# Re-expressed synchronisation of the MoE expert loop: waits at the start of each trip on the vector and tensor engines, and the weight-ring handshake of the overflow windows

A Trainium2 kernel in raw Bass, reviewed for correctness before it was run.

## The reference

~~~python
import jax, jax.numpy as jnp
from jax import lax
import numpy as np
D_MODEL = 1024
BATCH = 1
SEQ = 256
DEPTH = 2
CHUNK = 64
LOOKBACK_CHUNKS = 8
BAND = (LOOKBACK_CHUNKS + 1) * CHUNK
N_MIXERS = 2
N_HEADS = 16
HEAD_DIM = D_MODEL // N_HEADS
MAX_REL = 128
N_REL = 2 * MAX_REL + 1
SSM_GROUP = 16
SSM_GROUPS = D_MODEL // SSM_GROUP
SSM_STATE = 64
DT_MIN = 1e-3
DT_MAX = 1e-1
N_EXPERT_GROUPS = 4
EXPERTS_PER_GROUP = 8
N_EXPERTS = N_EXPERT_GROUPS * EXPERTS_PER_GROUP
TOP_K = 2
D_EXPERT = D_MODEL // 4
RMS_EPS = 1e-6
NEG_BIG = -1e30
kernel_name = "interleaved_chunkattn_s5_hiermoe"
def rms_norm(x, g):
    x32 = x.astype(jnp.float32)
    y = x32 * lax.rsqrt(jnp.mean(x32 * x32, axis=-1, keepdims=True) + RMS_EPS)
    return (y * g.astype(jnp.float32)).astype(x.dtype)
def chunked_rel_attention(h, w_qkv, w_o, rel_bias):
    b, s, _ = h.shape
    nc = s // CHUNK
    q, k, v = jnp.split(h @ w_qkv, 3, axis=-1)
    q = q.reshape(b, nc, CHUNK, N_HEADS, HEAD_DIM)
    pad = ((0, 0), (LOOKBACK_CHUNKS * CHUNK, 0), (0, 0))
    def gather_band(t):
        t = jnp.pad(t, pad).reshape(b, nc + LOOKBACK_CHUNKS, CHUNK, N_HEADS, HEAD_DIM)
        return jnp.concatenate([t[:, j:j + nc] for j in range(LOOKBACK_CHUNKS + 1)], axis=2)
    kb, vb = gather_band(k), gather_band(v)
    scores = jnp.einsum('bcqhd,bckhd->bhcqk', q, kb).astype(jnp.float32) * (HEAD_DIM ** -0.5)
    q_pos = LOOKBACK_CHUNKS * CHUNK + jnp.arange(CHUNK)
    dist = q_pos[:, None] - jnp.arange(BAND)[None, :]
    rel_idx = jnp.clip(dist, -MAX_REL, MAX_REL) + MAX_REL
    bias = rel_bias[:, rel_idx].astype(jnp.float32)
    key_chunk = jnp.arange(nc)[:, None] - LOOKBACK_CHUNKS + jnp.arange(BAND)[None, :] // CHUNK
    valid = key_chunk >= 0
    scores = jnp.where(valid[None, None, :, None, :], scores + bias[None, :, None], NEG_BIG)
    p = jax.nn.softmax(scores, axis=-1).astype(vb.dtype)
    o = jnp.einsum('bhcqk,bckhd->bcqhd', p, vb).reshape(b, s, D_MODEL)
    return o @ w_o
def _complex_affine_combine(e1, e2):
    a1r, a1i, b1r, b1i = e1
    a2r, a2i, b2r, b2i = e2
    ar = a2r * a1r - a2i * a1i
    ai = a2r * a1i + a2i * a1r
    br = a2r * b1r - a2i * b1i + b2r
    bi = a2r * b1i + a2i * b1r + b2i
    return (ar, ai, br, bi)
def s5_mixer(h, lambda_re, lambda_im, log_step, b_re, b_im, c_re, c_im, d_skip, w_out):
    bsz, s, _ = h.shape
    h32 = h.astype(jnp.float32)
    u = h32.reshape(bsz, s, SSM_GROUPS, SSM_GROUP)
    lam_re = jnp.minimum(lambda_re.astype(jnp.float32), -1e-4)
    lam_im = lambda_im.astype(jnp.float32)
    step = jnp.exp(log_step.astype(jnp.float32))[:, None]
    decay = jnp.exp(lam_re * step)
    ang = lam_im * step
    abar_re = decay * jnp.cos(ang)
    abar_im = decay * jnp.sin(ang)
    denom = lam_re * lam_re + lam_im * lam_im
    num_re = abar_re - 1.0
    f_re = ((num_re * lam_re + abar_im * lam_im) / denom)[..., None]
    f_im = ((abar_im * lam_re - num_re * lam_im) / denom)[..., None]
    br = b_re.astype(jnp.float32)
    bi = b_im.astype(jnp.float32)
    bbar_re = f_re * br - f_im * bi
    bbar_im = f_re * bi + f_im * br
    bu_re = jnp.einsum('blgc,gpc->blgp', u, bbar_re)
    bu_im = jnp.einsum('blgc,gpc->blgp', u, bbar_im)
    a_re = jnp.broadcast_to(abar_re, bu_re.shape)
    a_im = jnp.broadcast_to(abar_im, bu_im.shape)
    _, _, x_re, x_im = lax.associative_scan(_complex_affine_combine, (a_re, a_im, bu_re, bu_im), axis=1)
    y = (jnp.einsum('blgp,gcp->blgc', x_re, c_re.astype(jnp.float32))
         - jnp.einsum('blgp,gcp->blgc', x_im, c_im.astype(jnp.float32)))
    y = y.reshape(bsz, s, D_MODEL) + d_skip.astype(jnp.float32) * h32
    y = jax.nn.gelu(y).astype(h.dtype)
    a, g = jnp.split(y @ w_out, 2, axis=-1)
    return a * jax.nn.sigmoid(g)
def hierarchical_moe(h, w_group_router, b_group_router, w_expert_router, b_expert_router,
                     w_gate, w_up, w_down):
    bsz, s, d = h.shape
    t = h.reshape(-1, d)
    group_logits = (t @ w_group_router).astype(jnp.float32) + b_group_router.astype(jnp.float32)
    group_prob = jax.nn.softmax(group_logits, axis=-1)
    g_prob, g_idx = lax.top_k(group_prob, 1)
    exp_logits = (jnp.einsum('td,gde->tge', t, w_expert_router).astype(jnp.float32)
                  + b_expert_router.astype(jnp.float32))
    sel_logits = jnp.take_along_axis(exp_logits, g_idx[:, :, None], axis=1)[:, 0]
    top_logits, e_idx = lax.top_k(sel_logits, TOP_K)
    e_w = jax.nn.softmax(top_logits, axis=-1) * g_prob
    global_idx = g_idx * EXPERTS_PER_GROUP + e_idx
    gates = jnp.sum(jax.nn.one_hot(global_idx, N_EXPERTS, dtype=jnp.float32) * e_w[..., None], axis=1)
    out = jnp.zeros(t.shape, jnp.float32)
    for e in range(N_EXPERTS):
        hid = jax.nn.silu(t @ w_gate[e]) * (t @ w_up[e])
        out = out + gates[:, e:e + 1] * (hid @ w_down[e]).astype(jnp.float32)
    return out.astype(h.dtype).reshape(bsz, s, d)
def setup_inputs(seed: int = 0) -> dict:
    key = jax.random.key(seed)
    ks = jax.random.split(key, 24)
    n_attn = (DEPTH + 1) // 2
    n_ssm = DEPTH // 2
    D, F = D_MODEL, D_EXPERT
    nrm = jax.random.normal
    f32 = jnp.float32
    log_step = jax.random.uniform(ks[5], (n_ssm, SSM_GROUPS), f32,
                                  float(np.log(DT_MIN)), float(np.log(DT_MAX)))
    lam_im_base = jnp.pi * jnp.arange(SSM_STATE, dtype=f32)
    return {
        "x": nrm(ks[0], (BATCH, SEQ, D), f32),
        "norm_mix": 1.0 + 0.02 * nrm(ks[1], (DEPTH, D), f32),
        "norm_ffn": 1.0 + 0.02 * nrm(ks[2], (DEPTH, D), f32),
        "norm_final": 1.0 + 0.02 * nrm(ks[3], (D,), f32),
        "attn_w_qkv": nrm(ks[4], (n_attn, D, 3 * D), f32) * D ** -0.5,
        "attn_w_o": nrm(ks[6], (n_attn, D, D), f32) * D ** -0.5,
        "attn_rel_bias": 0.1 * nrm(ks[7], (n_attn, N_HEADS, N_REL), f32),
        "ssm_lambda_re": -0.5 + 0.01 * nrm(ks[8], (n_ssm, SSM_GROUPS, SSM_STATE), f32),
        "ssm_lambda_im": lam_im_base + 0.01 * nrm(ks[9], (n_ssm, SSM_GROUPS, SSM_STATE), f32),
        "ssm_log_step": log_step,
        "ssm_b_re": nrm(ks[10], (n_ssm, SSM_GROUPS, SSM_STATE, SSM_GROUP), f32) * (2 * SSM_GROUP) ** -0.5,
        "ssm_b_im": nrm(ks[11], (n_ssm, SSM_GROUPS, SSM_STATE, SSM_GROUP), f32) * (2 * SSM_GROUP) ** -0.5,
        "ssm_c_re": nrm(ks[12], (n_ssm, SSM_GROUPS, SSM_GROUP, SSM_STATE), f32) * SSM_STATE ** -0.5,
        "ssm_c_im": nrm(ks[13], (n_ssm, SSM_GROUPS, SSM_GROUP, SSM_STATE), f32) * SSM_STATE ** -0.5,
        "ssm_d": nrm(ks[14], (n_ssm, D), f32),
        "ssm_w_out": nrm(ks[15], (n_ssm, D, 2 * D), f32) * D ** -0.5,
        "moe_w_group_router": nrm(ks[16], (DEPTH, D, N_EXPERT_GROUPS), f32) * D ** -0.5,
        "moe_b_group_router": 0.01 * nrm(ks[17], (DEPTH, N_EXPERT_GROUPS), f32),
        "moe_w_expert_router": nrm(ks[18], (DEPTH, N_EXPERT_GROUPS, D, EXPERTS_PER_GROUP), f32) * D ** -0.5,
        "moe_b_expert_router": 0.01 * nrm(ks[19], (DEPTH, N_EXPERT_GROUPS, EXPERTS_PER_GROUP), f32),
        "moe_w_gate": nrm(ks[20], (DEPTH, N_EXPERTS, D, F), f32) * D ** -0.5,
        "moe_w_up": nrm(ks[21], (DEPTH, N_EXPERTS, D, F), f32) * D ** -0.5,
        "moe_w_down": nrm(ks[22], (DEPTH, N_EXPERTS, F, D), f32) * F ** -0.5,
    }
def reference(x, norm_mix, norm_ffn, norm_final, attn_w_qkv, attn_w_o, attn_rel_bias,
              ssm_lambda_re, ssm_lambda_im, ssm_log_step, ssm_b_re, ssm_b_im, ssm_c_re, ssm_c_im,
              ssm_d, ssm_w_out, moe_w_group_router, moe_b_group_router, moe_w_expert_router,
              moe_b_expert_router, moe_w_gate, moe_w_up, moe_w_down):
    h = x
    for i in range(DEPTH):
        j = i // N_MIXERS
        hn = rms_norm(h, norm_mix[i])
        if i % N_MIXERS == 0:
            mix = chunked_rel_attention(hn, attn_w_qkv[j], attn_w_o[j], attn_rel_bias[j])
        else:
            mix = s5_mixer(hn, ssm_lambda_re[j], ssm_lambda_im[j], ssm_log_step[j],
                           ssm_b_re[j], ssm_b_im[j], ssm_c_re[j], ssm_c_im[j],
                           ssm_d[j], ssm_w_out[j])
        h = h + mix
        hn = rms_norm(h, norm_ffn[i])
        h = h + hierarchical_moe(hn, moe_w_group_router[i], moe_b_group_router[i],
                                 moe_w_expert_router[i], moe_b_expert_router[i],
                                 moe_w_gate[i], moe_w_up[i], moe_w_down[i])
    return rms_norm(h, norm_final)
_drawn_inputs = setup_inputs
def setup_inputs(seed=0):
    import zlib
    import numpy as np
    out = dict(_drawn_inputs(seed))
    spreads = {}
    factors = {}
    for name, (base, spread) in spreads.items():
        noise = np.random.default_rng([zlib.crc32(name.encode()), seed]).standard_normal(out[name].shape)
        drawn = base * np.exp(spread * noise) if base else spread * noise
        out[name] = __import__('jax').numpy.asarray(drawn.astype(out[name].dtype))
    for name, factor in factors.items():
        out[name] = (out[name] * factor).astype(out[name].dtype)
    return out
~~~

## The kernel before

This version passed the check below.

Parts that the change does not touch are left out, as marked.

~~~python
from contextlib import ExitStack
import numpy as np
import concourse.bass as bass
from concourse import mybir
F32 = mybir.dt.float32
F32R = mybir.dt.float32r
I32 = mybir.dt.int32
ALU = mybir.AluOpType
ACT = mybir.ActivationFunctionType
AX = mybir.AxisListType
P = 128
D = 1024
T = 256
TT = T // P
KT = D // P
H, HD = 16, 64
HP = H // 2
CH = 64
MAXREL = 128
NREL = 2 * MAXREL + 1
G, GC, NS = 64, 16, 64
ST = G * NS // P
NCH = T // CH
EG, EPG = 4, 8
E = EG * EPG
F = D // 4
FT = F // P
CAP = 64
WINDOWS = T // CAP
QUAD = 4
QS = QUAD * CAP
NQ = E // QUAD
NR = EG + E
EPS = 1e-6
NEG = -1e30
RING = 4
SLOT = 3 * D * F // P
REV = 2 * T - 1 - P
QCOL = 3 * D // RING
WCOL = D // RING
VCOL = 256
def trunk_program(nc, a, out):
    ctx = ExitStack()
    with ctx:
# ... lines 45 to 51 left out
        def sem(name):
            return ctx.enter_context(nc.semaphore(name))
# ... lines 54 to 99 left out
        yh = at("yh", [P, 2, D], 6144, F32R)
        yl = at("yl", [P, 2, D], 8192, F32R)
        pick = at("pick", [P, TT, QUAD, CAP], 10240, F32R)
        pickT = at("pickT", [P, 2, T], 10752, F32R)
        sg = at("sg", [P, 2, F], 11264)
        hid = at("hid", [P, 2, F], 11776)
        hidT = at("hidT", [P, 2, FT, P], 12288)
        gq = at("gq", [P, TT, QUAD], 12800)
        gslot = at("gslot", [P, 2], 12816)
        cosT = at("cosT", [P, ST, CH], 0 + 2048)
        sinT = at("sinT", [P, ST, CH], 4096)
        decayT = at("decayT", [P, 4, 4, 2, CH], 6144)
        tb = at("tb", [P, 4, 512], 8192)
        db = at("db", [P, 2, 512], 10240)
        zb = at("zb", [P, 2, 512], 11264)
        qb = at("qb", [P, 4, 512], 12288)
        yT = at("yT", [P, KT, T], 0)
        sc = at("sc", [P, 16, ST], 14336)
        dtmp = tb[:, 0, :]
        sig = at("sig", [P, 2, WCOL], 4096)
        assert arena + 4 * 14848 <= nc.sbuf_usable_end, (arena, nc.sbuf_usable_end)
        ps = ctx.enter_context(nc.psum_tensor("ps", [P, 8, 512], F32))
        rev_dram = nc.dram_tensor("rev_bias", (H, REV), F32).ap()
        x_loaded, small_loaded = sem("x_loaded"), sem("small_loaded")
        braw_loaded, craw_loaded = sem("braw_loaded"), sem("craw_loaded")
        rb_loaded, rev_ready, rev_stored, bias_loaded = (sem(n) for n in ("rb_loaded", "rev_ready", "rev_stored", "bias_loaded"))
        normw_loaded = sem("normw_loaded")
        const_ready, pool_chain = sem("const_ready"), sem("pool_chain")
        dve_chain = sem("dve_chain")
        slot_full = [sem(f"slot_full{s}") for s in range(RING)]
        slot_free = [sem(f"slot_free{s}") for s in range(RING)]
        ms_ready, rms_ready, xn_ready = sem("ms_ready"), sem("rms_ready"), sem("xn_ready")
        xh_ready, xl_ready = sem("xh_ready"), sem("xl_ready")
        tr_done, tr_evac = sem("tr_done"), sem("tr_evac")
        qkv_done, qkv_evac = sem("qkv_done"), sem("qkv_evac")
        step_ready, step_exp, ang_ready, ang_sin = (sem(n) for n in ("step_ready", "step_exp", "ang_ready", "ang_sin"))
        par_ready, par_turned, c_turned, b_ready, b_turned, prep_done = (
            sem(n) for n in ("par_ready", "par_turned", "c_turned", "b_ready", "b_turned", "prep_done"))
        s_done, nmax_ready, exp_done, p_ready, pt_done, pt_evac_a = (
            sem(n) for n in ("s_done", "nmax_ready", "exp_done", "p_ready", "pt_done", "pt_evac_a"))
        o_done, o_evac = sem("o_done"), sem("o_evac")
        proj_done, proj_added = sem("proj_done"), sem("proj_added")
        logit_done, sel_ready, rank_done = (sem(n) for n in ("logit_done", "sel_ready", "rank_done"))
        glog_ready, gexp_done, e2_ready, e2_done = (sem(n) for n in ("glog_ready", "gexp_done", "e2_ready", "e2_done"))
        count_ready = sem("count_ready")
        bu_done, bu_used, q_ready, q_used, y_done, y_used, gelu_in, gelu_done = (
            sem(n) for n in ("bu_done", "bu_used", "q_ready", "q_used", "y_done", "y_used", "gelu_in", "gelu_done"))
        glu_done, sig_done, glu_added = sem("glu_done"), sem("sig_done"), sem("glu_added")
        out_stored = sem("out_stored")
        xnT_free = sem("xnT_free")
        class MoeSems:
            def __init__(self, tag):
                for n in ("pick_ready", "gath_done", "xg_evac", "turn_done", "pt_evac", "gslot_ready", "gu_done",
                          "silu_done", "hid_ready", "hT_done", "hT_evac", "down_done", "yh_done", "yl_done",
                          "comb_done", "x_added", "chain", "window"):
                    self.__dict__[n] = sem(f"{n}_{tag}")
                self.full = None
                self.tag = tag
        main = [MoeSems(f"l{i}") for i in range(2)]
        more = [MoeSems(f"more{i}") for i in range(2)]
        for i in range(2):
            more[i].full = [sem(f"more_full{i}_{s}") for s in range(RING)]
        def full_before(layer):
            return 32 + layer * (NQ * 48 + 32)
        def start_of(S):
            return None
        block = ctx.enter_context(nc.Block())
        class Chain:
            def __init__(self, eng, s, start=0):
                self.eng, self.s, self.start, self.n = eng, s, start, 0
            def __call__(self, ins):
                self.n += 1
                ins.then_inc(self.s, 1)
                self.eng.wait_ge(self.s, self.start + self.n)
        @block.sync
        def _(sp):
            sp.dma_start(x[:], a["x"][0].rearrange("(t p) d -> p t d", p=P)).then_inc(x_loaded, 16)
            wqkv = a["attn_w_qkv"][0].rearrange("(k p) n -> p k n", p=P)
            wo = a["attn_w_o"][0].rearrange("(k p) n -> p k n", p=P)
            wout = a["ssm_w_out"][0].rearrange("(k p) n -> p k n", p=P)
            for s in range(RING):
                sp.dma_start(ring[:, s, :].rearrange("p (k n) -> p k n", k=KT),
                             wqkv[:, :, s * QCOL:(s + 1) * QCOL]).then_inc(slot_full[s], 16)
            for s in range(RING):
                sp.wait_ge(slot_free[s], 1)
                sp.dma_start(ring[:, s, 0:KT * WCOL].rearrange("p (k n) -> p k n", k=KT),
                             wo[:, :, s * WCOL:(s + 1) * WCOL]).then_inc(slot_full[s], 16)
            def expert(layer, e, s, full):
                r = E * layer + e
                sl = ring[:, s, :]
                wg = a["moe_w_gate"].rearrange("l e (p c) f -> p (l e) (c f)", p=P)
                wu = a["moe_w_up"].rearrange("l e (p c) f -> p (l e) (c f)", p=P)
                wd = a["moe_w_down"].rearrange("l e (p j) d -> p (l e) (j d)", p=P)
                n = D * F // P
                for i, w in enumerate((wg, wu, wd)):
                    src = w[:, bass.ds(r, 1), :].rearrange("p o n -> p (o n)")
                    sp.dma_start(sl[:, i * n:(i + 1) * n], src).then_inc(full[s], 16)
            def experts(layer):
                S = main[layer]
                for s in range(QUAD):
                    sp.wait_ge(slot_free[s], 2 + layer)
                    expert(layer, s, s, slot_full)
                with sp.Fori(1, NQ) as it:
                    for s in range(QUAD):
                        sp.wait_ge(S.down_done, 2 * it - 1 + s // 2)
                        expert(layer, QUAD * it + s, s, slot_full)
                sp.wait_ge(count_ready, layer + 1)
                most = sp.value_load(count_i[0:1, layer:layer + 1], min_val=0, max_val=T)
                R = more[layer]
                with sp.If(most > CAP):
                    sp.wait_ge(S.down_done, 2 * NQ)
                    with sp.Fori(0, WINDOWS - 1) as w:
                        with sp.Fori(0, NQ) as it:
                            for s in range(QUAD):
                                sp.wait_ge(R.down_done, 2 * NQ * w + 2 * it)
                                expert(layer, QUAD * it + s, s, R.full)
                    sp.wait_ge(R.down_done, 2 * NQ * (WINDOWS - 1))
                sp.nop()
            experts(0)
            for s in range(RING):
                sp.wait_ge(main[0].down_done, 2 * NQ - 1 + s // 2)
                dst = ring[:, s, 0:KT * 2 * WCOL].rearrange("p (k h n) -> p k h n", k=KT, h=2)
                for h in range(2):
                    sp.dma_start(dst[:, :, h, :], wout[:, :, h * D + s * WCOL:h * D + (s + 1) * WCOL])\
                      .then_inc(slot_full[s], 16)
            experts(1)
            for tt in range(TT):
                sp.wait_ge(xn_ready, 2 * 4 + tt + 1)
                sp.dma_start(out[0, tt * P:(tt + 1) * P, :], xn[:, tt, :]).then_inc(out_stored, 16)
            sp.wait_ge(out_stored, 16 * TT)
        @block.gpsimd
        def _(pool):
            pc = Chain(pool, pool_chain)
            norms = [a["norm_mix"][0], a["norm_ffn"][0], a["norm_mix"][1], a["norm_ffn"][1], a["norm_final"]]
            def load_normw(i):
                if i:
                    pool.wait_ge(xn_ready, 2 * i)
                pool.dma_start(normw[:], norms[i].rearrange("(o d) -> o d", o=1).to_broadcast([P, D]))\
                    .then_inc(normw_loaded, 16)
            load_normw(0)
            nc.gpsimd.memset(ones[:], 1.0).then_inc(const_ready, 1)
            pc(nc.gpsimd.memset(ident[:], 0.0))
            pc(nc.gpsimd.memset(before[:], 1.0))
            nc.gpsimd.affine_select(out=ident[:], in_=ident[:], compare_op=ALU.not_equal, fill=1.0, base=0,
                                    pattern=[[-1, P]], channel_multiplier=1).then_inc(const_ready, 1)
            nc.gpsimd.affine_select(out=before[:], in_=before[:], compare_op=ALU.is_gt, fill=0.0, base=0,
                                    pattern=[[1, P]], channel_multiplier=-1).then_inc(const_ready, 1)
            nc.gpsimd.iota(slot_iota[:], pattern=[[1, CAP]], base=0, channel_multiplier=0,
                           allow_small_or_imprecise_dtypes=True).then_inc(const_ready, 1)
            nc.gpsimd.iota(rev_e[:], pattern=[[-1, E]], base=E, channel_multiplier=0,
                           allow_small_or_imprecise_dtypes=True).then_inc(const_ready, 1)
            nc.gpsimd.iota(rev_g[:], pattern=[[-1, EG]], base=EG, channel_multiplier=0,
                           allow_small_or_imprecise_dtypes=True).then_inc(const_ready, 1)
            nc.gpsimd.memset(b_blk[:], 0.0).then_inc(const_ready, 1)
            nc.gpsimd.memset(cT[:], 0.0).then_inc(const_ready, 1)
            load_normw(1)
            pool.wait_ge(rev_ready, 1)
            pool.dma_start(rev_dram, rb_rev[:]).then_inc(rev_stored, 16)
            pool.wait_ge(rev_stored, 16)
            pool.wait_ge(prep_done, 1)
            ap = rev_dram
            lo = bass.AP(tensor=ap.tensor, offset=T - P, ap=[[1, P], [REV, H], [1, P]])
            hi = bass.AP(tensor=ap.tensor, offset=0, ap=[[1, P], [REV, H], [1, 2 * P]])
            pool.dma_start(bias[:, :, 0:P], lo).then_inc(bias_loaded, 16)
            pool.dma_start(bias[:, :, P:3 * P], hi).then_inc(bias_loaded, 16)
            for i in range(2, 5):
                load_normw(i)
        @block.scalar
        def _(act):
# ... lines 269 to 350 left out
            def moe_act(S, n):
                for u in range(4):
                    act.wait_ge(S.gath_done, 4 * n + u + 1)
                    nc.scalar.copy(xg[:, 2 * u:2 * u + 2, :], ps[:, u % 2, :].rearrange("p (c s) -> p c s", c=2))\
                      .then_inc(S.xg_evac, 1)
                act.wait_ge(S.turn_done, n + 1)
                nc.scalar.copy(pickT[:], ps[:, 5, :].rearrange("p (r t) -> p r t", r=2)).then_inc(S.pt_evac, 1)
                for r in range(2):
                    act.wait_ge(S.gu_done, 2 * n + r + 1)
                    nc.scalar.activation(sg[:, r, :], ps[:, 2 + r, 0:F], ACT.Silu).then_inc(S.silu_done, 1)
                for r in range(2):
                    act.wait_ge(S.hT_done, 2 * n + r + 1)
                    nc.scalar.copy(hidT[:, r], ps[:, 4, 0:F].rearrange("p (j s) -> p j s", j=FT)).then_inc(S.hT_evac, 1)
                    act.wait_ge(S.down_done, 2 * n + r + 1)
                    act.wait_ge(S.gslot_ready, 2 * n + 2)
                    nc.scalar.activation(yh[:, r, :].rearrange("p (b n) -> p b n", b=2), ps[:, 6:8, :], ACT.Copy,
                                         scale=gslot[:, r:r + 1]).then_inc(S.yh_done, 1)
            def layer_moe(layer):
# ... lines 369 to 377 left out
                nc.scalar.activation(small[:, 9, :], small[:, 8, :], ACT.Exp).then_inc(e2_done, 1)
                with act.Fori(0, NQ) as it:
                    moe_act(main[layer], it)
                act.wait_ge(count_ready, layer + 1)
                most = act.value_load(count_i[0:1, layer:layer + 1], min_val=0, max_val=T)
                with act.If(most > CAP):
                    with act.Fori(0, WINDOWS - 1) as w:
                        with act.Fori(0, NQ) as it:
                            moe_act(more[layer], w * NQ + it)
                act.nop()
            layer_moe(0)
# ... lines 389 to 403 left out
        def _(dve):
            lk = Chain(dve, dve_chain)
            V = nc.vector
# ... lines 407 to 442 left out
            MAGIC = float(1.5 * 2 ** 23)
# ... lines 444 to 452 left out
            PI = float(np.nextafter(np.float32(np.pi), np.float32(0)))
# ... lines 454 to 540 left out
                def bc(ap, n):
                    return ap.unsqueeze(2).to_broadcast([P, TT, n])
                r0, r1, r2, r3, r4, r5 = (route[:, j] for j in range(6))
                v0, v1, v2, v3 = (small[:, j, :] for j in (7, 8, 9, 10))
                m1 = small[:, 11, :]
                gl, el = glog[:, :, 0:EG], glog[:, :, EG:]
                dve.wait_ge(logit_done, layer + 1)
                lk(V.tensor_tensor(glog[:], ps[:, 2, 0:TT * NR].rearrange("p (t n) -> p t n", t=TT),
                                   router_b[:, layer].unsqueeze(1).to_broadcast([P, TT, NR]), ALU.add))
                lk(V.tensor_reduce(v0.unsqueeze(2), gl, AX.X, ALU.max))
                V.tensor_tensor(r1[:, :, 0:EG], gl, bc(v0, EG), ALU.subtract).then_inc(glog_ready, 1)
                lk(V.tensor_tensor(r2[:, :, 0:EG], gl, bc(v0, EG), ALU.is_equal))
                lk(V.tensor_tensor(r3[:, :, 0:EG], r2[:, :, 0:EG], rev_g[:].unsqueeze(1).to_broadcast([P, TT, EG]), ALU.mult))
                lk(V.tensor_reduce(v1.unsqueeze(2), r3[:, :, 0:EG], AX.X, ALU.max))
                lk(V.tensor_tensor(r2[:, :, 0:EG], rev_g[:].unsqueeze(1).to_broadcast([P, TT, EG]), bc(v1, EG), ALU.is_equal))
                dve.wait_ge(gexp_done, layer + 1)
                lk(V.tensor_reduce(v1.unsqueeze(2), r0[:, :, 0:EG], AX.X, ALU.add))
                lk(V.reciprocal(v3, v1))
                lk(V.tensor_scalar(r3[:, :, 0:EG], r2[:, :, 0:EG], 1.0, -NEG, ALU.subtract, ALU.mult))
                for tt in range(TT):
                    hot = r2[:, tt, 0:EG].unsqueeze(2).to_broadcast([P, EG, EPG])
                    low = r3[:, tt, 0:EG].unsqueeze(2).to_broadcast([P, EG, EPG])
                    e4 = r4[:, tt, :].rearrange("p (g e) -> p g e", g=EG)
                    lk(V.tensor_tensor(e4, el[:, tt, :].rearrange("p (g e) -> p g e", g=EG), hot, ALU.mult))
                    lk(V.tensor_tensor(e4, e4, low, ALU.add))
                reve = rev_e[:].unsqueeze(1).to_broadcast([P, TT, E])
                def first_max(src, top, hot):
                    lk(V.tensor_reduce(top.unsqueeze(2), src, AX.X, ALU.max))
                    lk(V.tensor_tensor(r3, src, bc(top, E), ALU.is_equal))
                    lk(V.tensor_tensor(r1, r3, reve, ALU.mult))
                    lk(V.tensor_reduce(v0.unsqueeze(2), r1, AX.X, ALU.max))
                    lk(V.tensor_tensor(hot, reve, bc(v0, E), ALU.is_equal))
                first_max(r4, m1, r5)
                lk(V.scalar_tensor_tensor(out=r0, in0=r5, scalar=2.0 * NEG, in1=r4, op0=ALU.mult, op1=ALU.add))
                first_max(r0, v2, r2)
                V.tensor_tensor(v1, v2, m1, ALU.subtract).then_inc(e2_ready, 1)
                V.tensor_tensor(sel[:], r5, r2, ALU.add).then_inc(sel_ready, 1)
                dve.wait_ge(e2_done, layer + 1)
                lk(V.tensor_scalar(v0, v2, 1.0, None, ALU.add))
                lk(V.reciprocal(m1, v0))
                lk(V.tensor_tensor(v0, m1, v3, ALU.mult))
                lk(V.tensor_tensor(v1, v0, v2, ALU.mult))
                lk(V.tensor_tensor(r0, r5, bc(v0, E), ALU.mult))
                lk(V.tensor_tensor(r1, r2, bc(v1, E), ALU.mult))
                lk(V.tensor_tensor(gates[:], r0, r1, ALU.add))
                dve.wait_ge(rank_done, layer + 1)
                lk(V.tensor_scalar(r0, ps[:, 3, 0:TT * E].rearrange("p (t e) -> p t e", t=TT), 1.0, None, ALU.add))
                lk(V.tensor_tensor(r1, r0, sel[:], ALU.mult))
                lk(V.tensor_scalar(rank[:], r1, -1.0, None, ALU.add))
                lk(V.tensor_reduce(r0[:, 0, 0:1], ps[:, 3, TT * E:(TT + 1) * E], AX.X, ALU.max))
                V.tensor_copy(count_i[:, layer:layer + 1], r0[:, 0, 0:1]).then_inc(count_ready, 1)
                dve.wait_ge(count_ready, layer + 1)
            def moe_dve(S, n, it, w=None):
                CHAIN = 2
                dve.wait_ge(S.turn_done, n)
                c = Chain(dve, S.chain, CHAIN * n)
                c(V.tensor_copy(gq[:], gates[:, :, bass.ds(QUAD * it, QUAD)]))
                if w is not None:
                    dve.wait_ge(S.window, w + 1)
                for tt in range(TT):
                    rk = rank[:, tt, bass.ds(QUAD * it, QUAD)].unsqueeze(2).to_broadcast([P, QUAD, CAP])
                    V.tensor_tensor(pick[:, tt], slot_iota[:].unsqueeze(1).to_broadcast([P, QUAD, CAP]), rk,
                                    ALU.is_equal).then_inc(S.pick_ready, 1)
                dve.wait_ge(S.turn_done, n + 1)
                for h in range(2):
                    part = slice(CAP * h, CAP * (h + 1))
                    V.tensor_copy(gslot[part, :], ps[part, 4, 256:256 + 2 * QUAD].rearrange("p (r e) -> p r e", r=2)
                                  [:, :, :].rearrange("p r e -> p (r e)")[:, h:h + 7:6]).then_inc(S.gslot_ready, 1)
                for r in range(2):
                    dve.wait_ge(S.silu_done, 2 * n + r + 1)
                    V.tensor_tensor(hid[:, r, :], sg[:, r, :], ps[:, 2 + r, F:2 * F], ALU.mult).then_inc(S.hid_ready, 1)
                for r in range(2):
                    dve.wait_ge(S.yh_done, 2 * n + r + 1)
                    dve.wait_ge(S.gslot_ready, 2 * n + 2)
                    V.scalar_tensor_tensor(out=yl[:, r, :].rearrange("p (b n) -> p b n", b=2), in0=ps[:, 6:8, :],
                                           scalar=gslot[:, r:r + 1],
                                           in1=yh[:, r, :].bitcast(F32).rearrange("p (b n) -> p b n", b=2),
                                           op0=ALU.mult, op1=ALU.subtract).then_inc(S.yl_done, 1)
                for u in range(4):
                    tt, h = divmod(u, 2)
                    dve.wait_ge(S.comb_done, 4 * n + u + 1)
                    xs = x[:, tt, 512 * h:512 * (h + 1)]
                    V.tensor_tensor(xs, xs, ps[:, u % 2, :], ALU.add).then_inc(S.x_added, 1)
                c(V.tensor_copy(small[:, 7, :], small[:, 6, :]))
                dve.wait_ge(S.x_added, 4 * n + 4)
                assert c.n == CHAIN
            def layer_moe(layer):
                i = 2 * layer + 1
                norm(i)
                for tt in range(TT):
                    dve.wait_ge(xh_ready, 2 * layer + tt + 1)
                    V.tensor_tensor(xl[:, tt, :], xn[:, tt, :], xh[:, tt, :].bitcast(F32), ALU.subtract).then_inc(xl_ready, 1)
                routing(layer)
                with dve.Fori(0, NQ) as it:
                    moe_dve(main[layer], it, it)
                most = dve.value_load(count_i[0:1, layer:layer + 1], min_val=0, max_val=T)
                with dve.If(most > CAP):
                    with dve.Fori(0, WINDOWS - 1) as w:
                        V.tensor_scalar(rank[:], rank[:], float(CAP), None, ALU.subtract)\
                         .then_inc(more[layer].window, 1)
                        with dve.Fori(0, NQ) as it:
                            moe_dve(more[layer], w * NQ + it, it, w)
                dve.nop()
            layer_moe(0)
            norm(2)
            dec_s, c1s, s1s = par[:, 2, :], par[:, 3, :], par[:, 4, :]
            wc, ws, u1, u2, u3, u4 = (sc[:, j, :] for j in range(6))
            dve.wait_ge(tr_done, 12)
            lk(V.memset(cosT[:, :, 0:1], 1.0))
# ... lines 650 to 742 left out
        def _(pe):
# ... lines 744 to 758 left out
            def qkv(u0, u1):
                for u in range(u0, u1):
# ... lines 761 to 778 left out
                    if u % 6 == 5:
                        pe.wait_ge(qkv_done, u + 1)
                        pe.sem_inc(slot_free[u // 6], 1)
            qkv(0, 6)
            pe.wait_ge(craw_loaded, 64)
# ... lines 784 to 814 left out
            def attend(hp):
                pe.wait_ge(p_ready, 2 * hp + 2)
                if hp:
                    pe.wait_ge(pt_evac_a, hp)
                for h in range(2):
                    for j in range(3):
                        ins = nc.tensor.transpose(ps[:, 4 + h, j * P:(j + 1) * P],
                                                  s_sb[:, hp % 2, h, j * P:(j + 1) * P], ident[:])
                ins.then_inc(pt_done, 1)
                pe.wait_ge(pt_evac_a, hp + 1)
                if hp >= 2:
                    pe.wait_ge(o_evac, hp - 1)
                for h in range(2):
                    rows = slice(HD * h, HD * (h + 1))
                    cols = slice(HD * (2 * hp + h), HD * (2 * hp + h + 1))
                    b = 6 + hp % 2
                    mm(ps[rows, b, 0:P], v[:, 0, cols], pT[:, h, 0:P], start=True, stop=True)
                    mm(ps[rows, b, P:T], v[:, 0, cols], pT[:, h, P:2 * P], start=True, stop=False)
                    ins = mm(ps[rows, b, P:T], v[:, 1, cols], pT[:, h, 2 * P:3 * P], start=False, stop=True)
                ins.then_inc(o_done, 1)
            scores(0)
            for hp in range(HP):
                if hp + 1 < HP:
                    scores(hp + 1)
                attend(hp)
            pe.wait_ge(o_evac, HP)
            for u in range(2 * RING):
                s, tt = divmod(u, 2)
                pe.wait_ge(slot_full[s], 32)
                if u >= 2:
                    pe.wait_ge(proj_added, u - 1)
                w = ring[:, s, 0:KT * WCOL].rearrange("p (k n) -> p k n", k=KT)
                for kt in range(KT):
                    ins = mm(ps[:, u % 2, 0:WCOL], oT[:, kt, tt * P:(tt + 1) * P], w[:, kt, :],
                             start=(kt == 0), stop=(kt == KT - 1))
                ins.then_inc(proj_done, 1)
                if tt == 1:
                    pe.wait_ge(proj_done, u + 1)
                    pe.sem_inc(slot_free[s], 1)
            def router(layer):
                pe.wait_ge(small_loaded, 16 * 18)
                for tt in range(TT):
                    for kt in range(KT):
                        ins = mm(ps[:, 2, tt * NR:(tt + 1) * NR], xnT[:, kt, tt * P:(tt + 1) * P],
                                 router_w[:, layer, kt, :], start=(kt == 0), stop=(kt == KT - 1))
                ins.then_inc(logit_done, 1)
                pe.wait_ge(sel_ready, layer + 1)
                mm(ps[:, 3, 0:E], before[:], sel[:, 0, :], start=True, stop=True)
                mm(ps[:, 3, E:2 * E], before[:], sel[:, 1, :], start=True, stop=False)
                mm(ps[:, 3, E:2 * E], ones[:], sel[:, 0, :], start=False, stop=True)
                mm(ps[:, 3, 2 * E:3 * E], ones[:], sel[:, 0, :], start=True, stop=False)
                mm(ps[:, 3, 2 * E:3 * E], ones[:], sel[:, 1, :], start=False, stop=True).then_inc(rank_done, 1)
            def moe_pe(S, n, full, start):
                pe.wait_ge(S.pick_ready, 2 * n + 2)
                pe.wait_ge(S.x_added, 4 * n)
                xs = [t[:].rearrange("p t (q c) -> p t q c", c=KT) for t in (xh, xl)]
                for u in range(4):
                    if u >= 2:
                        pe.wait_ge(S.xg_evac, 4 * n + u - 1)
                    for c in range(2):
                        for i in range(2 * TT):
                            part, tt = divmod(i, TT)
                            ins = mm(ps[:, u % 2, c * QS:(c + 1) * QS], xs[part][:, tt, :, 2 * u + c],
                                     pick[:, tt].rearrange("p e s -> p (e s)"), start=(i == 0), stop=(i == 2 * TT - 1))
                    ins.then_inc(S.gath_done, 1)
                for r in range(2):
                    for tt in range(TT):
                        nc.tensor.transpose(ps[:, 5, (2 * r + tt) * P:(2 * r + tt + 1) * P],
                                            pick[:, tt, 2 * r:2 * r + 2].rearrange("p e s -> p (e s)").bitcast(F32), ident[:])
                for r in range(2):
                    for tt in range(TT):
                        ins = mm(ps[:, 4, 256 + QUAD * r:256 + QUAD * (r + 1)],
                                 pick[:, tt, 2 * r:2 * r + 2].rearrange("p e s -> p (e s)").bitcast(F32), gq[:, tt, :],
                                 start=(tt == 0), stop=(tt == TT - 1))
                ins.then_inc(S.turn_done, 1)
                pe.wait_ge(S.xg_evac, 4 * n + 4)
                pe.wait_ge(S.gslot_ready, 2 * n + 2)
                for r in range(2):
                    for h in range(2):
                        pe.wait_ge(full[2 * r + h], start + 48 * (n + 1))
                    for c in range(KT):
                        for h in range(2):
                            s = 2 * r + h
                            w = ring[:, s, 0:2 * KT * F].rearrange("p (u c f) -> p u c f", u=2, c=KT)[:, :, c, :]
                            ins = mm(ps[CAP * h:CAP * (h + 1), 2 + r, :], xg[:, c, CAP * s:CAP * (s + 1)], w,
                                     start=(c == 0), stop=(c == KT - 1))
                    ins.then_inc(S.gu_done, 1)
                for r in range(2):
                    pe.wait_ge(S.hid_ready, 2 * n + r + 1)
                    for j in range(FT):
                        ins = nc.tensor.transpose(ps[:, 4, j * P:(j + 1) * P], hid[:, r, j:F:FT], ident[:])
                    ins.then_inc(S.hT_done, 1)
                    pe.wait_ge(S.hT_evac, 2 * n + r + 1)
                    if r:
                        pe.wait_ge(S.yl_done, 2 * n + 1)
                    for j in range(FT):
                        for b in range(2):
                            for h in range(2):
                                s = 2 * r + h
                                w = ring[:, s, 2 * KT * F:].rearrange("p (j d) -> p j d", j=FT)[:, j, 512 * b:512 * (b + 1)]
                                ins = mm(ps[CAP * h:CAP * (h + 1), 6 + b, :], hidT[:, r, j, CAP * h:CAP * (h + 1)], w,
                                         start=(j == 0), stop=(j == FT - 1))
                    ins.then_inc(S.down_done, 1)
                pe.wait_ge(S.yl_done, 2 * n + 2)
                pe.wait_ge(S.pt_evac, n + 1)
                for u in range(4):
                    tt, b = divmod(u, 2)
                    if u >= 2:
                        pe.wait_ge(S.x_added, 4 * n + u - 1)
                    for i in range(4):
                        r, y = i // 2, (yh, yl)[i % 2]
                        ins = mm(ps[:, u % 2, :], pickT[:, r, tt * P:(tt + 1) * P], y[:, r, 512 * b:512 * (b + 1)],
                                 start=(i == 0), stop=(i == 3))
                    ins.then_inc(S.comb_done, 1)
            def layer_moe(layer):
                turn(2 * layer + 1)
                router(layer)
                pe.wait_ge(xl_ready, 2 * layer + 2)
                with pe.Fori(0, NQ) as it:
                    moe_pe(main[layer], it, slot_full, full_before(layer))
                pe.wait_ge(count_ready, layer + 1)
                most = pe.value_load(count_i[0:1, layer:layer + 1], min_val=0, max_val=T)
                with pe.If(most > CAP):
                    with pe.Fori(0, WINDOWS - 1) as w:
                        with pe.Fori(0, NQ) as it:
                            moe_pe(more[layer], w * NQ + it, more[layer].full, 0)
                pe.nop()
            layer_moe(0)
            turn(2)
            def inputs(n):
                k, q = divmod(n, 4)
                if n:
                    pe.wait_ge(bu_used, n)
                for i in range(2):
                    for r in range(2):
                        for j in range(4):
                            rows = slice(32 * j, 32 * (j + 1))
                            o = (2 * i + r) * CH
                            ins = mm(ps[:, j, o:o + CH], bT[rows, r, 2 * q + i, :], xnT[rows, 2 * q + i, k * CH:(k + 1) * CH],
                                     start=True, stop=True, tile_position=(32 * j, 0))
                ins.then_inc(bu_done, 1)
            inputs(0)
            for n in range(4 * NCH):
                k, q = divmod(n, 4)
                if n + 1 < 4 * NCH:
                    inputs(n + 1)
                pe.wait_ge(q_ready, n + 1)
                if q == 0 and k >= 2:
                    pe.wait_ge(gelu_in, k - 1)
                for i in range(2):
                    for m, c in enumerate((0, 1, 2, 2)):
                        for j in range(4):
                            rows = slice(32 * j, 32 * (j + 1))
                            ins = mm(ps[rows, 4 + k % 2, (2 * q + i) * CH:(2 * q + i + 1) * CH],
                                     cT[:, c, 8 * q + 4 * i + j, :],
                                     qb[:, m, :].rearrange("p (j i t) -> p j i t", j=4, i=2)[:, j, i, :],
                                     start=(m == 0), stop=(m == 3), tile_position=(0, 32 * j))
                ins.then_inc(q_used, 1)
                if q == 3:
                    pe.wait_ge(q_used, n + 1)
                    pe.sem_inc(y_done, 1)
            pe.wait_ge(gelu_done, NCH)
            for u in range(2 * RING):
                s, tt = divmod(u, 2)
                pe.wait_ge(slot_full[s], full_before(1))
                if u >= 2:
                    pe.wait_ge(glu_added, u - 1)
                w = ring[:, s, 0:KT * 2 * WCOL].rearrange("p (k n) -> p k n", k=KT)
                for kt in range(KT):
                    ins = mm(ps[:, u % 2, :], yT[:, kt, tt * P:(tt + 1) * P], w[:, kt, :],
                             start=(kt == 0), stop=(kt == KT - 1))
                ins.then_inc(glu_done, 1)
                if tt == 1:
                    pe.wait_ge(glu_done, u + 1)
                    pe.sem_inc(slot_free[s], 1)
            layer_moe(1)
_INS = ["x", "norm_mix", "norm_ffn", "norm_final", "attn_w_qkv", "attn_w_o", "attn_rel_bias", "ssm_lambda_re",
        "ssm_lambda_im", "ssm_log_step", "ssm_b_re", "ssm_b_im", "ssm_c_re", "ssm_c_im", "ssm_d", "ssm_w_out",
        "moe_w_group_router", "moe_b_group_router", "moe_w_expert_router", "moe_b_expert_router", "moe_w_gate",
        "moe_w_up", "moe_w_down"]
def kernel(**inputs):
# ... lines 996 to 999 left out
    for name in _INS:
        arr = np.ascontiguousarray(inputs[name])
        arrays[f"in_{name}"] = arr
        aps[name] = nc.dram_tensor(f"in_{name}", arr.shape, mybir.dt.from_np(arr.dtype), kind="ExternalInput").ap()
    out = nc.dram_tensor("out_0", (1, T, D), F32, kind="ExternalOutput").ap()
# ... lines 1005 to 1008 left out
~~~

## The change

The change trims the synchronisation of the expert loop to what other waits do not already give. Two trip-start waits are dropped, because the vector engine's earlier waits and `pick_ready` already carry the same ordering. In the overflow path the sync engine's ring refill now follows a dedicated credit semaphore, `ring_passed`. The tensor engine primes it with one credit and adds one after each trip's down projection has completed.

~~~diff
--- before.py
+++ after.py
@@ -150,9 +150,9 @@
         class MoeSems:
             def __init__(self, tag):
                 for n in ("pick_ready", "gath_done", "xg_evac", "turn_done", "pt_evac", "gslot_ready", "gu_done",
                           "silu_done", "hid_ready", "hT_done", "hT_evac", "down_done", "yh_done", "yl_done",
-                          "comb_done", "x_added", "chain", "window"):
+                          "comb_done", "x_added", "chain", "window", "ring_passed"):
                     self.__dict__[n] = sem(f"{n}_{tag}")
                 self.full = None
                 self.tag = tag
         main = [MoeSems(f"l{i}") for i in range(2)]
@@ -210,9 +210,9 @@
                     sp.wait_ge(S.down_done, 2 * NQ)
                     with sp.Fori(0, WINDOWS - 1) as w:
                         with sp.Fori(0, NQ) as it:
                             for s in range(QUAD):
-                                sp.wait_ge(R.down_done, 2 * NQ * w + 2 * it)
+                                sp.wait_ge(R.ring_passed, NQ * w + it + 1)
                                 expert(layer, QUAD * it + s, s, R.full)
                     sp.wait_ge(R.down_done, 2 * NQ * (WINDOWS - 1))
                 sp.nop()
             experts(0)
@@ -591,9 +591,8 @@
                 V.tensor_copy(count_i[:, layer:layer + 1], r0[:, 0, 0:1]).then_inc(count_ready, 1)
                 dve.wait_ge(count_ready, layer + 1)
             def moe_dve(S, n, it, w=None):
                 CHAIN = 2
-                dve.wait_ge(S.turn_done, n)
                 c = Chain(dve, S.chain, CHAIN * n)
                 c(V.tensor_copy(gq[:], gates[:, :, bass.ds(QUAD * it, QUAD)]))
                 if w is not None:
                     dve.wait_ge(S.window, w + 1)
@@ -865,9 +864,8 @@
                 mm(ps[:, 3, 2 * E:3 * E], ones[:], sel[:, 0, :], start=True, stop=False)
                 mm(ps[:, 3, 2 * E:3 * E], ones[:], sel[:, 1, :], start=False, stop=True).then_inc(rank_done, 1)
             def moe_pe(S, n, full, start):
                 pe.wait_ge(S.pick_ready, 2 * n + 2)
-                pe.wait_ge(S.x_added, 4 * n)
                 xs = [t[:].rearrange("p t (q c) -> p t q c", c=KT) for t in (xh, xl)]
                 for u in range(4):
                     if u >= 2:
                         pe.wait_ge(S.xg_evac, 4 * n + u - 1)
@@ -934,11 +932,15 @@
                     moe_pe(main[layer], it, slot_full, full_before(layer))
                 pe.wait_ge(count_ready, layer + 1)
                 most = pe.value_load(count_i[0:1, layer:layer + 1], min_val=0, max_val=T)
                 with pe.If(most > CAP):
+                    pe.sem_inc(more[layer].ring_passed, 1)
                     with pe.Fori(0, WINDOWS - 1) as w:
                         with pe.Fori(0, NQ) as it:
-                            moe_pe(more[layer], w * NQ + it, more[layer].full, 0)
+                            n = w * NQ + it
+                            moe_pe(more[layer], n, more[layer].full, 0)
+                            pe.wait_ge(more[layer].down_done, 2 * n + 2)
+                            pe.sem_inc(more[layer].ring_passed, 1)
                 pe.nop()
             layer_moe(0)
             turn(2)
             def inputs(n):
~~~

## The check

The check is the build for the chip, then a run in the instruction-level simulator with its race detector on. The run must end, and the outputs must be finite and agree with the reference within bounds. The ways it can end:

A. it passes
B. a data race: two accesses to the same memory (SBUF, PSUM or DRAM) that nothing orders, a PSUM bank conflict among them
C. a semaphore race: a wait that different increments can meet, or an increment or clear that is not ordered with a wait and can change what the wait sees
D. deadlock or hang: instructions wait on each other for ever, whether the build finds the cycle, the simulator stops, or the run times out
E. NaN or inf turns up in an output or on the way
F. wrong values: finite, but they differ from the reference by more than the check allows
G. a read of memory that was never written or still holds another tile's data, or an access out of bounds
H. the build refuses the kernel: no space, an operand or instruction that the hardware rules do not allow, or a check of the builder such as low-precision accumulation
I. the chip stops the program with an error

## The review, before the run

**`gq` and `pick` after `dve.wait_ge(S.turn_done, n)` is removed.** The vector engine writes both. The last tensor-engine reads in trip n-1 are the gate matmuls that end in `ins.then_inc(S.turn_done, 1)`, issued after the gather and the transposes. In trip n-1 the vector engine itself runs `dve.wait_ge(S.turn_done, n + 1)`, which is value n in the next trip's terms. The removed wait is therefore already satisfied in program order.
- For n = 0 the removed wait asked for 0, so it ordered nothing.
- Entering `more`, the vector engine has waited for `main` `turn_done` 8.
- Layer 1's first trip reuses memory overlaid by `qb`. It never got protection from this wait, since `main[1].turn_done` starts at 0.

**PSUM banks 0 and 1 after `pe.wait_ge(S.x_added, 4 * n)` is removed.** This place deserves the least trust. In trip n-1 the combine waits only up to `x_added` 4n-2, so the vector engine's last two reads of `ps[:, u % 2, :]` may still be running when the tensor engine reaches trip n.
- The gather now starts behind `pe.wait_ge(S.pick_ready, 2 * n + 2)` alone.
- Those increments come from trip n's `pick` writes. On the vector queue they follow trip n-1's closing `dve.wait_ge(S.x_added, 4 * n + 4)`, whose value is 4n in trip n's numbering.
- With n = 1, `pick_ready` >= 4 can be met only by trip 1's two writes, which are issued after `x_added` >= 4. The order is transitive and complete.
- The ScalarE evacuation of the same banks is covered by trip n-1's `pe.wait_ge(S.xg_evac, 4 * n + 4)`.
- In the first `more` trip, `pick_ready` also follows the vector engine's wait for `main` `x_added` 32.

**Other buffers between trips**
- `xg` and `pickT`: ScalarE writes them behind this trip's `gath_done` and `turn_done`, which follow the previous trip's matmuls on the tensor engine.
- Banks 2 and 3: released through `hid_ready`, which follows `silu_done`.
- Bank 5: released through `pt_evac`.
- Banks 6 and 7: released through `yl_done`.
- `hid` and `gslot`: rewritten after the vector engine's `yh_done` waits and, for its own `yl` reads of `gslot`, its `comb_done` waits.
- `yh`: rewritten after `down_done`.
- `yl`: rewritten after `comb_done`.

None of these relied on the removed waits.

**`ring_passed` counts.** The primer makes it 1. After overflow trip n the tensor engine waits `down_done` >= 2n+2 and increments, giving n+2. The sync engine waits `NQ * w + it + 1`, which is n+1.
- Trip 0 needs 1, the primer.
- Trip 1 needs 2, after trip 0.
- Trip 23 needs 24, after trip 22.

With 24 trips the final value is 25, so no wait asks for a credit that never comes. Before the change the wait was `down_done` >= 2n, the same count that the tensor engine now waits for before this credit.

**Primer safety.** The primer is posted without waiting for the main loop's last matmuls. The sync engine first runs `sp.wait_ge(S.down_done, 2 * NQ)`, so no refill overwrites a slot that `main` still reads.

**Completion.** A sequencer increment alone does not mean earlier matmuls have finished. Here each trip's credit follows a wait on `down_done`, which is attached to the last matmul of the down projection, the last to read the ring. The kernel already uses this pattern with `slot_free`.

**Deadlock.** The sync engine loads trip n from credits of trips up to n-1. The tensor engine waits for trip n's `full` at 48(n+1) after the primer or the previous credit. There is no cycle. Both engines branch on the same `count_i` value, so neither enters the overflow path alone.

**Semaphore races.** Only the tensor engine increments `ring_passed`, in program order, and only the sync engine waits on it. Each `MoeSems` has its own copy.

**Build.** Counting the visible declarations gives about 150 semaphores before and 154 after, under the 256 on the core, of which some are reserved. `n = w * NQ + it` is the same expression `moe_pe` already received, and `2 * n + 2` already appears inside it. No new SBUF or PSUM is used.

**Numerics.** No arithmetic changes. With 256 tokens and two of 32 experts each, the mean load is 16, so a count above 64 is unlikely and the overflow branch probably does not run in the check.

Chances: A 93%, B 2%, C 1.5%, D 1%, E 0.3%, F 0.5%, G 0.2%, H 1.3%, I 0.2%.

Forecast: A

## The result

The version passed the check.

## Which parts matter

Each of these was run through the same check:

- the change without its part at lines 214 to 214 (from `sp.wait_ge(R.down_done, 2 * NQ * w + 2 * it)`) of the kernel before: passed the check
- the change without its part at lines 595 to 595 (from `dve.wait_ge(S.turn_done, n)`) of the kernel before: passed the check
- the change without its part at lines 938 to 940 (from `with pe.Fori(0, WINDOWS - 1) as w:`) of the kernel before: passed the check

## Why

The version passes because each dropped trip-start wait was already implied by another wait, and because the check does not take the overflow branch that uses the new semaphore. That semaphore's counts are consistent on paper, but the runs leave them untested.

**Banks 0 and 1 across trips.** The last combine units of a trip may still be being read by the vector engine when the tensor engine finishes the trip. Within the combine it only waits `pe.wait_ge(S.x_added, 4 * n + u - 1)`, which reaches 4n+2 at u = 3. The next trip's gather writes the same banks.
- What holds the gather back is `pe.wait_ge(S.pick_ready, 2 * n + 2)`. Each trip raises `pick_ready` exactly twice, so only the new trip's two `pick` writes can meet it.
- On the vector queue those writes stand behind `dve.wait_ge(S.x_added, 4 * n + 4)`, which closes the trip before. For trip 1 that is `x_added` >= 4, the value the removed tensor-engine wait asked for.

The `main` loop runs in every check, and it passed without the removed wait. Had the vector engine written `pick` before the last adds of the trip before, `pick_ready` would no longer prove the adds finished, and the gather could overwrite a bank still being read (not run).

**`gq` and `pick`.** Their readers on the tensor engine end at `ins.then_inc(S.turn_done, 1)`. The vector engine passes `dve.wait_ge(S.turn_done, n + 1)` inside the same trip, so the old start-of-trip wait for `n` repeated it. The run that kept that old wait also passed, as a redundant wait should.

**Weight ring in the overflow path.** With 3 windows of 8 trips, the sync engine waits `NQ * w + it + 1`, that is 1 to 24. The tensor engine supplies 1 before the loops and one per trip, 25 in all. Each of the 24 trip credits follows `pe.wait_ge(more[layer].down_done, 2 * n + 2)`, the count at which the old `2 * NQ * w + 2 * it` released the next trip. The early first credit is harmless because `sp.wait_ge(S.down_done, 2 * NQ)` comes first on the sync engine.

**What the left-out runs decide.** Without the tensor-engine part at lines 938 to 940, `ring_passed` would be short of credits however that part is divided between first credit and loop credits.
- With no first credit, the sync engine stops at `sp.wait_ge(R.ring_passed, NQ * w + it + 1)`, which precedes its `expert` load. The tensor engine stops in `moe_pe` at `pe.wait_ge(full[2 * r + h], start + 48 * (n + 1))`, which precedes its loop credit. Each then waits for the other.
- With the first credit alone, the sync engine stops at its second trip, which needs 2.

Either would hang if the branch were taken, yet that run passed. So `most > CAP` was false in both layers and the overflow loops did not execute. The pass with the old `down_done` wait kept says nothing about the ring either, for the same reason.

**Not settled.** The new handshake built but was never exercised; its correctness rests on the counts above. No run isolates the removed `x_added` wait. A credit sent before the `down_done` wait was not run.

## On a chip

The simulator pass leaves the overflow path open on a chip: inputs that put more than 64 tokens on one expert would run the new handshake for the first time, as the code and the left-out runs show. There the credit's `pe.sem_inc` follows a wait on `down_done`; the Trainium skill's page "PSUM — Partial Sum Buffer" says an increment made by the sequencer alone does not show that earlier matmuls have completed. No chip run is shown.

## The review in hindsight

The forecast was right. The deciding step was the chain for banks 0 and 1: "On the vector queue they follow trip n-1's closing `dve.wait_ge(S.x_added, 4 * n + 4)`", checked with n = 1. It turned the most dangerous-looking removal into a repeated wait.

The `ring_passed` counts, 1 to 24 needed and 25 supplied, agree with the code. The remark that "the overflow branch probably does not run in the check" was an estimate from mean load. The run without lines 938 to 940 confirms it, because that version would hang if the branch were taken.

One small gap: the list of buffers between trips leaves out `sg`, `hidT` and bank 4, which holds the `hid` transposes and the gate columns from 256. Bank 4 is safe, since the tensor engine passes `pe.wait_ge(S.gslot_ready, 2 * n + 2)` and `pe.wait_ge(S.hT_evac, 2 * n + r + 1)` in the same trip. `sg` is released through `hid_ready` and `hidT` is rewritten behind `hT_done`, but no line of the review closes these three.

## What to carry to other kernels

When a wait is removed, look for a remaining wait whose increments can only come after the same event, and follow that event through the queue of the engine that posts them, with real values for one trip. When a change lies under a data-dependent branch, find out whether the check takes the branch: here a version whose handshake lacked credits still passed, so the pass does not vouch for the new counts. For a credit raised by a sequencer, check that a wait that covers the last engine instruction using the memory, or an explicit drain, stands before it or, as for the first credit here, that such a wait stands on the engine that uses the credit.
